# Two transformer layers: gated FFNs around a mixer with two attention branches

A Trainium2 kernel in Tile, and a series of changes to it. Each change is traced through the code, then its result is given.

The kernel runs two layers of FFN, mixer and FFN over 256 tokens; large products are three fp32r matmuls on high and low halves (`mm3`), and weight pieces are loaded by DMA and split on ScalarE and VectorE. The code sets its own order: every `mm3` calls `tick`, which advances `clock`, runs due deferred closures through `flush`, splits a weight part when one is due and, on every third or fifth tick, calls `side_step` to resume the attention generator. Attention jobs have three stages: s1 writes scores and P, s2_ transposes P into pT, s3 multiplies by V. Large tiles take one of fifteen `s4` slots and return it with `drop`; many smaller ones share the `s2` slots, and PSUM has the tags `tr`, `sc`, `a0` and `a1` with two banks each. Semaphores follow tile accesses, while flags and `side_until` decide when the main code may use what attention produced.

## The inputs

The reference program's inputs, by name, type and shape:

~~~text
x: float32 [1, 256, 1024]
ffn1_norm: float32 [2, 1024]
ffn1_wg: float32 [2, 1024, 2816]
ffn1_wu: float32 [2, 1024, 2816]
ffn1_wd: float32 [2, 2816, 1024]
mix_norm: float32 [2, 1024]
w_in: float32 [2, 1024, 4888]
cmpk_pos: float32 [2, 32, 64]
cmpk_w1: float32 [2, 2048, 128]
cmpk_w2: float32 [2, 128, 64]
cmpv_pos: float32 [2, 32, 64]
cmpv_w1: float32 [2, 2048, 128]
cmpv_w2: float32 [2, 128, 64]
w_branch_nsa: float32 [2, 512, 1024]
w_branch_moba: float32 [2, 512, 1024]
w_out: float32 [2, 1024, 1024]
ffn2_norm: float32 [2, 1024]
ffn2_wg: float32 [2, 1024, 2816]
ffn2_wu: float32 [2, 1024, 2816]
ffn2_wd: float32 [2, 2816, 1024]
final_norm: float32 [1024]
~~~

## The kernel

This version passes the check below.

~~~python
from contextlib import ExitStack
import numpy as np
import concourse.bass as bass
import concourse.tile as tile
from concourse import mybir
from concourse._compat import with_exitstack
F32 = mybir.dt.float32
F32R = mybir.dt.float32r
BF16 = mybir.dt.bfloat16
AF = mybir.ActivationFunctionType
OP = mybir.AluOpType
AX = mybir.AxisListType
S, D, L, F = 256, 1024, 2, 2816
HD, NH, G = 64, 8, 2
NT = S // 128
KD = D // 128
NF = F // 256
CMP_LEN, CMP_STRIDE, CMP_HIDDEN = 32, 16, 128
NC_ = S // CMP_STRIDE - 1
EPS, NEG, TINY = 1e-6, -1e30, 1e-30
THETA = 10000.0
CONSTS = ("ident", "rope", "ropec", "cneg", "cok", "causal", "hmask", "sel")
NORMS = ("ffn1_norm", "mix_norm", "ffn2_norm")
C_Q, C_G, C_KV2, C_QB, C_KB, C_VB, C_GA = 0, 512, 920, 1304, 1816, 2328, 2840
WIDTH = {C_G: 408, C_KV2: 384}
ORDER = [C_Q, C_KV2, C_G, C_GA, None, C_GA + 512, C_QB, C_KB, C_VB, C_GA + 1024, C_GA + 1536]
EVERY = 3
SIDE = 3
PAIR = 5
AD = 10
ST = (1, 4)
def constants():
    f = np.float32
    inv = (f(THETA) ** (-np.arange(0, HD, 2, dtype=f) / f(HD))).astype(f)
    def table(pos):
        a = pos.astype(f)[:, None] * inv[None, :]
        c, s = np.cos(a).astype(f), np.sin(a).astype(f)
        return np.concatenate([c, c, -s, s], axis=1)
    t = np.arange(S)
    rope = table(t).reshape(NT, 128, 2 * HD).transpose(1, 0, 2)
    end = np.arange(NC_) * CMP_STRIDE + CMP_LEN - 1
    ropec = np.zeros((64, 2 * HD), f)
    for g in range(G):
        ropec[32 * g:32 * g + NC_] = table(end)
    ok = np.zeros((S, 16), bool)
    ok[:, :NC_] = end[None, :] <= t[:, None]
    ok = ok.reshape(NT, 128, 16).transpose(1, 0, 2)
    causal = np.where(np.arange(128)[None, :] <= np.arange(128)[:, None], f(0), f(NEG))
    hmask = (np.arange(128)[:, None] // 16 == np.arange(NH)[None, :]).astype(f)
    sel = np.zeros((2, 2, 32, 2, 32), f)
    for j in range(2):
        sel[j, :, np.arange(32), j, np.arange(32)] = 1
    sel = sel.reshape(128, 2, 32)
    return {
        "rope": np.ascontiguousarray(rope),
        "ropec": ropec,
        "cneg": np.ascontiguousarray(np.where(ok, f(0), f(NEG))),
        "cok": np.ascontiguousarray(ok.astype(f)),
        "causal": causal,
        "hmask": hmask,
        "sel": sel,
        "ident": np.eye(128, dtype=f),
    }
@with_exitstack
def hybrid_kernel(ctx: ExitStack, tc: tile.TileContext, T, out):
    nc = tc.nc
    PS = bass.MemoryType.PSUM
    const = ctx.enter_context(tc.tile_pool(name="const", bufs=1))
    wp = ctx.enter_context(tc.tile_pool(name="wp", bufs=1))
    p4 = ctx.enter_context(tc.tile_pool(name="p4", bufs=1))
    p2 = ctx.enter_context(tc.tile_pool(name="p2", bufs=1))
    sm = ctx.enter_context(tc.tile_pool(name="sm", bufs=4))
    psum = ctx.enter_context(tc.tile_pool(name="psum", bufs=2, space=PS))
    ctx.enter_context(tc.manual_schedule())
    slots, held = list(range(15)), {}
    def s4(name, shape, dt=F32):
        i = slots.pop(0)
        a = p4.tile(shape, dt, name=name, tag=f"s4_{i}", bufs=1)
        held[id(a)] = i, a
        return a
    def drop(*tiles):
        slots.extend(held.pop(id(a))[0] for a in tiles)
    def hTp(name, shape, dt):
        return p4.tile(shape, dt, name=name, tag="hT", bufs=4)
    def s2(name, shape, dt=F32):
        return p2.tile(shape, dt, name=name, tag="s2", bufs=4)
    def bank(tag, name, shape):
        return psum.tile(shape, F32, name=name, tag=tag)
    clock = [0]
    later = []
    side = {"gen": None, "need": None, "every": SIDE}
    flags = set()
    def defer(n, fn):
        later.append((clock[0] + n, fn))
        later.sort(key=lambda e: e[0])
    def flush(ahead=0):
        while later and later[0][0] <= clock[0] + ahead:
            later.pop(0)[1]()
    def side_step():
        if side["gen"] is None or (side["need"] and side["need"] not in flags):
            return False
        try:
            side["need"] = next(side["gen"])
        except StopIteration:
            side["gen"] = None
        return True
    def side_until(flag):
        while flag not in flags:
            assert side_step(), flag
            flush(1)
    def mm3(ps, x, w, start, stop):
        nc.tensor.matmul(ps, x[0], w[0], start=start, stop=False)
        nc.tensor.matmul(ps, x[0], w[1], start=False, stop=False)
        nc.tensor.matmul(ps, x[1], w[0], start=False, stop=stop)
        tick()
    def tick():
        clock[0] += 1
        flush()
        split_tick()
        if clock[0] % side["every"] == 0:
            side_step()
    units, order, raws, done = [], {}, {}, {}
    def plan(key, src, shape):
        order[key] = len(units)
        units.append((src, shape))
    def plan_rows(key, w, r0, c0, k, n):
        plan(key, [w[r0:r0 + 128 * k, c0:c0 + n].rearrange("(k p) n -> p k n", p=128)], [128, k, n])
    for l in range(L):
        def plan_ffn(n):
            wg, wu, wd = T[f"ffn{n}_wg"], T[f"ffn{n}_wu"], T[f"ffn{n}_wd"]
            for f in range(F // 512):
                for nm, w in (("g", wg), ("u", wu)):
                    for h in range(2):
                        plan_rows((l, n, nm, f, h), w[l], 512 * h, 512 * f, 4, 512)
            for h in range(2):
                plan((l, n, "gu", h),
                     [w[l, 512 * h:512 * h + 512, F - 256:F].rearrange("(k p) n -> p k n", p=128) for w in (wg, wu)],
                     [128, 4, 2, 256])
            for f in range(NF):
                plan_rows((l, n, "d", f), wd[l], 256 * f, 0, 2, D)
        plan_ffn(1)
        for c0 in ORDER:
            if c0 is None:
                for a in range(2):
                    plan((l, "w1", a), [T[nm + "_w1"][l].rearrange("(h l d) n -> h d l n", h=2, d=HD)[:, :, 8 * a:8 * a + 8]
                                        for nm in ("cmpk", "cmpv")], [128, 8, 2, CMP_HIDDEN])
                continue
            for h in range(2):
                plan_rows((l, "in", c0, h), T["w_in"][l], 512 * h, c0, 4, WIDTH.get(c0, 512))
        for nm in ("w_branch_nsa", "w_branch_moba"):
            for c in range(2):
                plan_rows((l, nm, c, 0), T[nm][l], 0, 512 * c, 4, 512)
        for c in range(2):
            for h in range(2):
                plan_rows((l, "w_out", c, h), T["w_out"][l], 512 * h, 512 * c, 4, 512)
        plan_ffn(2)
    RAWS, BUFS = 3, 4
    stream = {"loaded": 0, "hi": 0, "lo": 0, "low": 0, "last": 0}
    def load_to(n):
        while stream["loaded"] < min(n, len(units)):
            i = stream["loaded"]
            src, shape = units[i]
            raws[i] = wp.tile(shape, F32, name="raw", tag="raw", bufs=RAWS)
            h = shape[1] // 2
            for a in (slice(0, h), slice(h, 2 * h)) if i < 2 else (slice(0, 2 * h),):
                for j, s in enumerate(src):
                    if len(s.shape) == 4:
                        for q in range(2):
                            nc.sync.dma_start(raws[i][64 * q:64 * q + 64, a, j], s[q, :, a])
                    else:
                        nc.sync.dma_start(raws[i][:, a, j] if len(src) > 1 else raws[i][:, a], s[:, a])
            stream["loaded"] += 1
    parts, ends = [], []
    for i, (_, shape) in enumerate(units):
        step = max(1, shape[1] // (4 if i == 0 else 2))
        parts += [(i, slice(a, a + step)) for a in range(0, shape[1], step)]
        ends.append(len(parts))
    def split_hi():
        i, a = parts[stream["hi"]]
        if i not in done:
            load_to(i + 1)
            done[i] = [wp.tile(units[i][1], F32R, name=nm, tag=nm, bufs=BUFS) for nm in ("hi", "lo")]
        nc.scalar.copy(done[i][0][:, a], raws[i][:, a])
        stream["hi"] += 1
        stream["last"] = clock[0]
    def split_lo():
        i, a = parts[stream["lo"]]
        hi, lo = done[i]
        nc.vector.tensor_sub(lo[:, a], raws[i][:, a], hi[:, a].bitcast(F32))
        stream["lo"] += 1
        if stream["lo"] == ends[i]:
            del raws[i]
            load_to(i + 1 + RAWS)
    def split_tick():
        if clock[0] - stream["last"] < EVERY:
            return
        n = stream["hi"]
        if n < ends[min(stream["low"] + BUFS, len(units)) - 1]:
            split_hi()
        if stream["lo"] < n:
            split_lo()
    def get(*keys):
        stream["low"] = order[keys[0]]
        for k in keys:
            while stream["hi"] < ends[order[k]]:
                split_hi()
            while stream["lo"] < ends[order[k]]:
                split_lo()
        return [done[order[k]] for k in keys]
    x = const.tile([128, NT, D], F32, name="x")
    K = {}
    for nm in CONSTS:
        K[nm] = const.tile(list(T[nm].shape), F32, name="c_" + nm)
    ident = K["ident"]
    nc.sync.dma_start(ident, T["ident"])
    graw = const.tile([L * KD, len(NORMS), 128], F32, name="graw")
    for j, nm in enumerate(NORMS):
        nc.scalar.dma_start(graw[:, j], T[nm].rearrange("l (k p) -> (l k) p", p=128))
    xin = T["x"][0].rearrange("(t p) d -> p t d", p=128)
    for h in range(2):
        nc.sync.dma_start(x[:, :, 512 * h:512 * h + 512], xin[:, :, 512 * h:512 * h + 512])
        if h == 0:
            load_to(1)
    load_to(RAWS)
    for nm in CONSTS[1:]:
        nc.gpsimd.dma_start(K[nm], T[nm])
    gcol = const.tile([128, len(NORMS) * L, KD], F32, name="gcol")
    def gain_columns(j):
        n = L * KD
        p = bank("tr", "pG", [128, n])
        nc.tensor.transpose(p, graw[:, j], ident[:n, :n])
        nc.vector.tensor_copy(gcol[:, j * L:j * L + L].rearrange("p a k -> p (a k)"), p)
    hk = const.tile([128, 64], F32, name="hk")
    nc.gpsimd.memset(hk, 0.0)
    hv = const.tile([128, NH, 16], F32, name="hv")
    nc.gpsimd.memset(hv, 0.0)
    kbd = const.tile([128, G, 2, 16], F32R, name="kbd")
    magic = const.tile([128, 1], F32, name="magic")
    nc.gpsimd.memset(magic, -0.5)
    ropeq = const.tile([128, NT, 2 * HD], F32, name="ropeq")
    spare = const.tile([128, 1], F32, name="spare")
    def more_constants():
        nc.vector.tensor_scalar(ropeq, K["rope"], HD ** -0.5, None, op0=OP.mult)
    class Norm:
        def __init__(self, i):
            self.g = gcol[:, i % 3 * L + i // 3] if i < 3 * L else None
            self.T = [None] * NT
            self.ss = [sm.tile([128, 3], F32, name=f"ss{t}", bufs=2) for t in range(NT)]
            self.v, self.r = [None] * NT, [None] * NT
            self.rh = [None] * NT
        def squares(self, t, c, n, i):
            sq = p2.tile([128, n], BF16, name="sq", tag="sq", bufs=1)
            nc.scalar.activation(sq, x[:, t, c:c + n], AF.Square, accum_out=self.ss[t][:, i:i + 1])
        def trans(self, t, h, wait=1):
            if h == 0:
                self.T[t] = [hTp("hT", [128, KD, 128], F32R) for _ in range(2)]
            hi, lo = self.T[t]
            p = bank("tr", "pT", [128, 4, 128])
            for k in range(4):
                f = 4 * h + k
                nc.tensor.transpose(p[:, k], x[:, t, 128 * f:128 * f + 128], ident)
            f = slice(4 * h, 4 * h + 4)
            xg = s2("xg", [128, 4, 128])
            nc.vector.tensor_mul(xg, p, self.g[:, f, None].to_broadcast([128, 4, 128]))
            nc.scalar.copy(hi[:, f], xg)
            defer(wait, lambda: nc.vector.tensor_sub(lo[:, f], xg, hi[:, f].bitcast(F32)))
        def root(self, t, n):
            v = sm.tile([128, 1], F32, name="v")
            nc.vector.tensor_scalar(v, self.ss[t][:, 0:1], 1.0 / D, EPS, op0=OP.mult, op1=OP.add)
            for i in range(1, n):
                nc.vector.scalar_tensor_tensor(v, self.ss[t][:, i:i + 1], 1.0 / D, v, op0=OP.mult, op1=OP.add)
            r = sm.tile([128, 1], F32, name="r")
            nc.gpsimd.tensor_tensor(r, v, magic, op=OP.pow)
            self.v[t], self.r[t] = v, r
        def refine(self, t):
            v, r = self.v[t], self.r[t]
            w = sm.tile([128, 1], F32, name="w")
            nc.vector.scalar_tensor_tensor(w, r, v, r, op0=OP.mult, op1=OP.mult)
            nc.vector.tensor_scalar(w, w, -0.5, 1.5, op0=OP.mult, op1=OP.add)
            nc.vector.tensor_mul(r, r, w)
            self.rh[t] = sm.tile([128, 1], F32, name="rh")
            nc.vector.tensor_scalar(self.rh[t], r, 0.5, None, op0=OP.mult)
        def lhs(self, k, t):
            return self.T[t][0][:, k], self.T[t][1][:, k]
    def transposes(pair, src):
        hi, lo = pair
        n = hi.shape[1]
        p = bank("tr", "pT", [128, n, 128])
        for k in range(n):
            nc.tensor.transpose(p[:, k], src[:, 128 * k:128 * k + 128], ident)
        nc.scalar.copy(hi, p)
        defer(1, lambda: nc.vector.tensor_sub(lo, p, hi.bitcast(F32)))
    def preload(func):
        nc.scalar.activation(spare, magic, func)
    def residual(nrm, t, h, ps, wait):
        xs = x[:, t, 512 * h:512 * h + 512]
        nc.vector.scalar_tensor_tensor(xs, ps, 0.5, xs, op0=OP.mult, op1=OP.add)
        defer(wait, lambda: nrm.trans(t, h))
        defer(wait + 1 if h else 2, lambda: nrm.squares(t, 512 * h, 512, h))
        if h == 1:
            defer(wait + 2, lambda: nrm.root(t, 2))
            defer(wait + 4, lambda: nrm.refine(t))
    def finish(nrm, g, y, t, h, ps):
        for i in range(h + 1):
            n = 512 // (h + 1)
            c = 512 * h + n * i
            xs = x[:, t, c:c + n]
            nc.vector.scalar_tensor_tensor(xs, ps[:, n * i:n * i + n], 0.5, xs, op0=OP.mult, op1=OP.add)
            nrm.squares(t, c, n, h + i)
        s = slice(512 * h, 512 * h + 512)
        if h == 1:
            nrm.root(t, 3)
        nc.vector.tensor_mul(y[:, s], x[:, t, s], g[:, s])
        if h == 1:
            nrm.refine(t)
            r = nrm.r[t]
            nc.vector.tensor_scalar(y[:, 0:512], y[:, 0:512], r, None, op0=OP.mult)
            nc.scalar.activation(y[:, s], y[:, s], AF.Copy, scale=r)
            for i, q in enumerate((nc.sync, nc.scalar)):
                s = slice(512 * i, 512 * i + 512)
                q.dma_start(out[0, 128 * t:128 * t + 128, s], y[:, s])
    def ffn(l, n, nrm):
        actT, tiles = [], []
        waiting = []
        def act_T(hl, t, a):
            waiting.append(([y[:, :, 128 * t:128 * t + 128] for y in hl], a))
            if len(waiting) == NT:
                both = waiting[:]
                waiting.clear()
                defer(AD, lambda: [transposes(*w) for w in both])
        for f in range(F // 512):
            hl = [s4("aT" + nm, [128, 4, S], F32R) for nm in "hl"]
            tiles += hl
            actT += [[y[:, k] for y in hl] for k in range(4)]
            sg = [s2("sg", [128, 512]) for _ in range(NT)]
            for nm in "gu":
                ps = [bank(f"a{t}", nm, [128, 512]) for t in range(NT)]
                steps = [(t, h) for t in range(NT) for h in range(2)] if f == 0 and nm == "g" and (l, n) != (0, 1) else \
                    [(t, h) for h in range(2) for t in range(NT)]
                for t, h in steps:
                    w = get(*((l, n, nm, f, i) for i in range(h if steps[1][1] == 0 else 0, h + 1)))[-1]
                    for k in range(4):
                        mm3(ps[t], nrm.lhs(4 * h + k, t), (w[0][:, k], w[1][:, k]), h == k == 0, h == 1 and k == 3)
                    if h == 0:
                        continue
                    if nm == "g":
                        nc.scalar.activation(sg[t], ps[t], AF.Silu, scale=nrm.r[t])
                    else:
                        nc.vector.scalar_tensor_tensor(sg[t], ps[t], nrm.r[t], sg[t], op0=OP.mult, op1=OP.mult)
                        act_T(hl, t, sg[t])
        aT = s4("aT", [128, 2, 2, S], F32R)
        tiles.append(aT)
        hl = [aT[:, j] for j in range(2)]
        actT += [[y[:, k] for y in hl] for k in range(2)]
        w = get(*((l, n, "gu", h) for h in range(2)))
        for t in range(NT):
            ps = bank(f"a{t}", "gu", [128, 2, 256])
            for k in range(KD):
                wk = w[k // 4]
                mm3(ps, nrm.lhs(k, t), (wk[0][:, k % 4], wk[1][:, k % 4]), k == 0, k == KD - 1)
            sg = s2("sg", [128, 256])
            nc.scalar.activation(sg, ps[:, 0], AF.Silu, scale=nrm.r[t])
            nc.vector.scalar_tensor_tensor(sg, ps[:, 1], nrm.r[t], sg, op0=OP.mult, op1=OP.mult)
            act_T(hl, t, sg)
        nxt = Norm(3 * l + (1 if n == 1 else 3))
        if nxt.g is None:
            g = T["final_norm"]
            gfin = s4("gfin", [128, D])
            nc.sync.dma_start(gfin, bass.AP(tensor=g.tensor, offset=g.offset, ap=[[0, 128], [1, D]]))
            ys = [s4("y", [128, D]) for _ in range(NT)]
        else:
            preload(AF.Exp)
        TAIL = 2
        ps = [[bank(f"a{t}", "dn", [128, 512]) for _ in range(2)] for t in range(NT)]
        def some(f, t, h):
            w = get(*((l, n, "d", i) for i in range(min(f, NF - TAIL), f + 1)))[-1]
            s = slice(512 * h, 512 * h + 512)
            for c in range(2):
                lhs = [y[:, 128 * t:128 * t + 128] for y in actT[2 * f + c]]
                mm3(ps[t][h], lhs, (w[0][:, c, s], w[1][:, c, s]), f == c == 0, f == NF - 1 and c == 1)
        for f in range(NF - TAIL):
            for t in range(NT):
                for h in range(2):
                    some(f, t, h)
        for t in range(NT):
            for h in range(2):
                for f in range(NF - TAIL, NF):
                    some(f, t, h)
                if nxt.g is None:
                    finish(nxt, gfin, ys[t], t, h, ps[t][h])
                else:
                    residual(nxt, t, h, ps[t][h], 4 + t)
        drop(*tiles)
        return nxt
    def rope(dst, ps, r, t, n, tab, split):
        C = tab[:, t, None, 0:HD].to_broadcast([128, n, HD])
        t1 = s2("rt1", [128, n, HD])
        nc.vector.scalar_tensor_tensor(t1, ps, r, C, op0=OP.mult, op1=OP.mult)
        t2 = s2("rt2", [128, n, HD])
        for a, b in ((0, 32), (32, 0)):
            Sn = tab[:, t, None, HD + a:HD + a + 32].to_broadcast([128, n, 32])
            nc.vector.scalar_tensor_tensor(t2[:, :, a:a + 32], ps[:, :, b:b + 32], r, Sn, op0=OP.mult, op1=OP.mult)
        if split:
            nc.vector.tensor_add(t1, t1, t2)
            nc.scalar.copy(dst[:, :, 0], t1)
            defer(1, lambda: nc.vector.tensor_sub(dst[:, :, 1], t1, dst[:, :, 0].bitcast(F32)))
        else:
            nc.vector.tensor_add(dst, t1[:, :, None, :].to_broadcast([128, n, 2, HD]),
                                 t2[:, :, None, :].to_broadcast([128, n, 2, HD]))
    def mixer(l, nrm):
        w2, pos = {}, {}
        praw = {}
        for j, nm in enumerate(("cmpk", "cmpv")):
            w2[j] = sm.tile([128, HD], F32, name=f"w2{j}", bufs=1)
            praw[j] = sm.tile([16, 2, HD], F32, name=f"pos{j}", bufs=1)
            pos[j] = sm.tile([128, 16], F32, name=f"posT{j}", bufs=1)
        def load_small():
            for j, nm in enumerate(("cmpk", "cmpv")):
                nc.sync.dma_start(praw[j], T[nm + "_pos"][l].rearrange("(h l) d -> l h d", h=2))
                nc.sync.dma_start(w2[j], T[nm + "_w2"][l])
        def project(key, lhs, nk, n, cb):
            w = get(*(key + (h,) for h in range(nk // 4)))
            for t in range(NT):
                ps = bank("a0", "pr", [128, n])
                for k in range(nk):
                    wk = w[k // 4]
                    mm3(ps, lhs(k, t), (wk[0][:, k % 4], wk[1][:, k % 4]), k == 0, k == nk - 1)
                cb(t, ps)
        def project_in(c0, cb, flag=None):
            project((l, "in", c0), nrm.lhs, KD, WIDTH.get(c0, 512), cb)
            defer(2, lambda: flags.add((l, flag)))
        gate = sm.tile([128, NT, NH, 3], F32, name="gate", bufs=2)
        kcd = s4("kcd", [128, NT, 2, G, 2, HD])
        ksd = s4("ksd", [128, NT, 2, G, 2, HD])
        vv = p2.tile([128, NT, 2, G * HD], F32, name="vv", tag="vv", bufs=1)
        qa = [s4("qa", [128, NH, 2, HD], F32R) for _ in range(NT)]
        X2 = [s4("X2", [128, 8, 2, 2, G, 16], F32R) for _ in range(2)]
        for a in range(2):
            nc.gpsimd.memset(X2[a].rearrange("p i j u g c -> p (i j u g) c")[:, :, NC_:].bitcast(F32), 0.0)
        def queries_T(src, d):
            for t in range(NT):
                d.append(s4("qT", [128, NH, 128], F32R))
                for a in range(0, NH, 4):
                    p = bank("tr", "pQ", [128, 4, 128])
                    for i in range(4):
                        nc.tensor.transpose(p[:, i], src[t][:, a + i].rearrange("p u d -> p (u d)").bitcast(F32), ident)
                    nc.scalar.copy(d[t][:, a:a + 4], p)
                drop(src[t])
                yield None
        def keys_T(src, pairs, hi, lo):
            for a in range(pairs):
                p = bank("tr", "pK2", [128, 2, S])
                for i in range(2):
                    for t in range(NT):
                        nc.tensor.transpose(p[:, i, 128 * t:128 * t + 128],
                                            src(t, 2 * a + i).rearrange("p u d -> p (u d)"), ident)
                h = hi(a)
                nc.scalar.copy(h, p)
                defer(1, lambda a=a, h=h, p=p: nc.vector.tensor_sub(lo(a), p, h.bitcast(F32)))
                if a % 2:
                    yield None
        def halves(hl, a, flag):
            for t in range(NT):
                pair = hl[0][:, t], hl[1][:, t]
                transposes(pair, a[:, t].rearrange("p h d -> p (h d)"))
                if t == NT - 1:
                    flags.add((l, flag))
                yield None
        def scaled(name, o, coef):
            a = s2(name, [128, NH, HD])
            nc.vector.tensor_mul(a, o, coef[:, :, None].to_broadcast([128, NH, HD]))
            return a
        def weights_of(s, gt):
            c = sm.tile([128, NH], F32, name="cf")
            nc.vector.tensor_scalar(c, s, TINY, None, op0=OP.max)
            nc.vector.reciprocal(c, c)
            if gt is not None:
                if len(gt.shape) == 3:
                    c2 = c.rearrange("p (h j) -> p h j", j=2)
                    nc.vector.tensor_mul(c2, c2, gt)
                else:
                    nc.vector.tensor_mul(c, c, gt)
            return c
        def positions():
            for j in range(2):
                pp = bank("tr", "pP", [128, 16])
                nc.tensor.transpose(pp, praw[j].rearrange("l h d -> l (h d)"), ident[:16, :16])
                nc.scalar.copy(pos[j], pp)
        vbd = [None]
        def compress():
            for j in range(2):
                p = bank("tr", "pK", [128, G, S])
                for g in range(G):
                    for t in range(NT):
                        nc.tensor.transpose(p[:, g, 128 * t:128 * t + 128],
                                            kcd[:, t, j, g].rearrange("p u d -> p (u d)"), ident)
                x2 = s2("x2", [128, 16, G, 16])
                pv = p.rearrange("p g (c i) -> p i g c", i=16)
                for h in range(2):
                    r = slice(64 * h, 64 * h + 64)
                    nc.vector.tensor_add(x2[r, :, :, 0:NC_], pv[r, :, :, h:h + NC_],
                                         pos[j][r, :, None, None].to_broadcast([64, 16, G, NC_]))
                for a in range(2):
                    src = x2[:, 8 * a:8 * a + 8, :, 0:NC_]
                    hi, lo = (X2[a][:, :, j, u, :, 0:NC_] for u in range(2))
                    nc.scalar.copy(hi, src)
                    nc.vector.tensor_sub(lo, src, hi.bitcast(F32))
                if j == 1:
                    flags.add((l, "X2"))
                    drop(kcd)
                yield None
        def compress_more():
            hx, th = [], []
            for j in range(2):
                hp = bank("sc", "hp", [128, G, 16])
                nc.tensor.matmul(hp.rearrange("p g c -> p (g c)"), HH[:, j], K["sel"][:, j], start=True, stop=True)
                hp = hp[:, :, 0:NC_]
                hx.append(sm.tile([128, G, NC_], F32, name="hx", bufs=2))
                nc.scalar.copy(hx[j], hp)
                y = sm.tile([128, G, NC_], F32, name="hy", bufs=1)
                nc.vector.tensor_mul(y, hx[j], hx[j])
                nc.vector.tensor_scalar(y, y, 0.044715, 1.0, op0=OP.mult, op1=OP.add)
                nc.vector.tensor_mul(y, y, hx[j])
                th.append(sm.tile([128, G, NC_], F32, name="hth", bufs=2))
                nc.scalar.activation(th[j], y, AF.Tanh, scale=float(np.sqrt(2 / np.pi)))
                nc.vector.tensor_scalar(th[j], th[j], 0.5, 0.5, op0=OP.mult, op1=OP.add)
                if j == 0:
                    nc.vector.tensor_mul(hk.rearrange("p (g c) -> p g c", g=G)[:, :, 0:NC_], th[0], hx[0])
                else:
                    for g in range(G):
                        nc.vector.tensor_mul(hv[:, 4 * g:4 * g + 4, 0:NC_],
                                             th[1][:, g, None, :].to_broadcast([128, 4, NC_]),
                                             hx[1][:, g, None, :].to_broadcast([128, 4, NC_]))
                yield None
            cp = bank("sc", "cp", [64, HD])
            nc.tensor.matmul(cp, hk, w2[0], start=True, stop=True)
            t1 = sm.tile([64, HD], F32, name="ct1", bufs=1)
            nc.vector.tensor_mul(t1, cp, K["ropec"][:, 0:HD])
            t2 = sm.tile([64, HD], F32, name="ct2", bufs=1)
            for a, b in ((0, 32), (32, 0)):
                nc.vector.tensor_mul(t2[:, a:a + 32], cp[:, b:b + 32], K["ropec"][:, HD + a:HD + a + 32])
            kc2 = sm.tile([64, 2, HD], F32, name="kc2", bufs=1)
            nc.vector.tensor_add(kc2, t1[:, None, :].to_broadcast([64, 2, HD]), t2[:, None, :].to_broadcast([64, 2, HD]))
            cp = bank("sc", "cp", [128, HD])
            nc.tensor.matmul(cp, hv.rearrange("p h c -> p (h c)"), w2[1], start=True, stop=True)
            vbd[0] = p2.tile([128, NH, HD], F32, name="vbd", tag="vbd", bufs=1)
            nc.vector.tensor_mul(vbd[0], cp[:, None, :].to_broadcast([128, NH, HD]),
                                 K["hmask"][:, :, None].to_broadcast([128, NH, HD]))
            yield None
            kp = bank("tr", "kp", [128, G, 32])
            nc.tensor.transpose(kp.rearrange("p g c -> p (g c)"), kc2.rearrange("p u d -> p (u d)"), ident[:64, :64])
            nc.scalar.copy(kbd[:, :, 0], kp[:, :, 0:16])
            nc.vector.tensor_sub(kbd[:, :, 1], kp[:, :, 0:16], kbd[:, :, 0].bitcast(F32))
        HH = sm.tile([128, 2, CMP_HIDDEN], F32, name="HH", bufs=1)
        def hidden():
            side_until((l, "X2"))
            w = get(*((l, "w1", a) for a in range(2)))
            ps = bank("a0", "hh", [128, 2, CMP_HIDDEN])
            for i in range(16):
                for u in range(2):
                    nc.tensor.matmul(ps, X2[i // 8][:, i % 8].rearrange("p j u g c -> p (j u g c)"), w[i // 8][u][:, i % 8],
                                     start=i == u == 0, stop=i == 15 and u == 1)
                if i % 2:
                    tick()
            nc.scalar.copy(HH, ps)
            drop(*X2)
            flags.add((l, "HH"))
        def attend_all(jobs):
            pairs = [jobs[i:i + 2] for i in range(0, len(jobs), 2)] + [[]] * 3
            side["every"] = PAIR
            for i in range(len(pairs)):
                for j in pairs[i - 2]:
                    j[2]()
                for a in range(2):
                    for d in (1, 0):
                        for j in pairs[i - d][a:a + 1]:
                            j[d]()
                if i == len(pairs) - 1:
                    side["every"] = SIDE
                yield None
        def compressed(t, qT, dst):
            st = {}
            def s1():
                sp = bank("sc", "cs", [128, NH, 2, 16])
                for h in range(NH):
                    nc.tensor.matmul(sp[:, h], qT[t][:, h], kbd[:, h // 4], start=True, stop=True)
                s = sm.tile([128, NH, 16], F32, name="cs1", bufs=2)
                nc.vector.tensor_add(s, sp[:, :, 0], K["cneg"][:, t, None, :].to_broadcast([128, NH, 16]))
                nc.vector.tensor_add(s, s, sp[:, :, 1])
                m = sm.tile([128, NH], F32, name="cm")
                nc.vector.tensor_reduce(m, s, axis=AX.X, op=OP.max)
                nc.vector.tensor_sub(s, s, m[:, :, None].to_broadcast([128, NH, 16]))
                nc.scalar.activation(s, s, AF.Exp)
                nc.vector.tensor_mul(s, s, K["cok"][:, t, None, :].to_broadcast([128, NH, 16]))
                su = sm.tile([128, NH], F32, name="csu")
                nc.vector.tensor_reduce(su, s, axis=AX.X, op=OP.add)
                st["s"], st["c"] = s, weights_of(su, gate[:, t, :, 0])
            def s2_():
                pt = bank("tr", "cpt", [128, 128])
                nc.tensor.transpose(pt, st["s"].rearrange("p h c -> p (h c)"), ident)
                st["pT"] = sm.tile([128, 128], F32, name="cpT", bufs=2)
                nc.scalar.copy(st["pT"], pt)
            def s3():
                o = bank("a1", "co", [128, NH, HD])
                nc.tensor.matmul(o, st["pT"], vbd[0], start=True, stop=True)
                nc.gpsimd.tensor_add(dst, dst, scaled("aC", o, st["c"]))
            return s1, s2_, s3
        def attend(t, heads, nj, qT, kT, v, finish):
            nk = t + 1
            per = 4 // nk
            items = [(h, j) for h in heads for j in range(nj)]
            O = {}
            for i0 in range(0, len(items), per):
                some = items[i0:i0 + per]
                st = {}
                def s1(i0=i0, some=some, st=st):
                    if i0 == 0:
                        O["su"] = sm.tile([128, NH], F32, name="su")
                    sp = bank("sc", "s", [128, per, 128 * nk])
                    for i in range(0, per, nj):
                        h = some[i][0]
                        for u in range(2):
                            nc.tensor.matmul(sp[:, i:i + nj], qT[t][:, h], kT(h, u, 128 * nk), start=u == 0, stop=u == 1)
                    own = sp[:, :, 128 * t:128 * t + 128]
                    nc.vector.tensor_add(own, own, K["causal"][:, None, :].to_broadcast([128, per, 128]))
                    m = sm.tile([128, per], F32, name="m")
                    nc.vector.tensor_reduce(m, sp, axis=AX.X, op=OP.max, negate=True)
                    P = p2.tile([128, per, nk, 128], F32, name="P", tag="P", bufs=2)
                    for i in range(per):
                        nc.scalar.activation(P[:, i].rearrange("p a b -> p (a b)"), sp[:, i], AF.Exp,
                                             bias=m[:, i:i + 1], accum_out=O["su"][:, i0 + i:i0 + i + 1])
                    st["P"] = P
                def s2_(st=st):
                    pt = bank("tr", "pt", [128, per * nk, 128])
                    for i in range(per):
                        for c in range(nk):
                            nc.tensor.transpose(pt[:, i * nk + c], st["P"][:, i, c], ident)
                    st["pT"] = p2.tile([128, per * nk, 128], F32, name="pT", tag="pT", bufs=2)
                    nc.scalar.copy(st["pT"], pt)
                def s3(i0=i0, some=some, st=st):
                    if i0 == 0:
                        O["o"] = bank("a1", "o", [128, NH, HD])
                    for i, (h, j) in enumerate(some):
                        for c in range(nk):
                            nc.tensor.matmul(O["o"][:, i0 + i], st["pT"][:, i * nk + c], v(h, c, j),
                                             start=c == 0, stop=c == nk - 1)
                    if i0 + per == len(items):
                        finish(O["o"], O["su"])
                yield s1, s2_, s3
        qb, kb, vb = [], [], []
        def attention():
            yield from compress()
            yield (l, "KV2")
            ks = [s4("ksT", [128, G, 2, S], F32R) for _ in range(2)]
            qaT = []
            yield from keys_T(lambda t, i: ksd[:, t, i % 2, i // 2], G, lambda g: ks[0][:, g], lambda g: ks[1][:, g])
            drop(ksd)
            yield (l, "Q")
            yield from queries_T(qa, qaT)
            yield (l, "HH")
            yield from compress_more()
            A = s4("A", [128, NT, NH, HD])
            jobs = []
            for t in range(NT):
                for g in range(G):
                    hs = slice(4 * g, 4 * g + 4)
                    def fin(o, su, t=t, hs=hs):
                        a = scaled("aS", o, weights_of(su, gate[:, t, hs, 1:3])).rearrange("p (h j) d -> p h j d", j=2)
                        nc.gpsimd.tensor_add(A[:, t, hs], a[:, :, 0], a[:, :, 1])
                    jobs += attend(t, range(4 * g, 4 * g + 4), 2, qaT, lambda h, u, n: ks[u][:, h // 4, :, 0:n],
                                   lambda h, c, j: vv[:, c, j, HD * (h // 4):HD * (h // 4) + HD], fin)
            jobs += [compressed(t, qaT, A[:, t]) for t in range(NT)]
            yield from attend_all(jobs)
            drop(*ks, *qaT)
            sA.extend(s4("s" + nm, [128, NT, 4, 128], F32R) for nm in "hl")
            yield from halves(sA, A, "sA")
            drop(A)
            yield (l, "KB")
            qbT = []
            kbT = [[], []]
            def half(u, a):
                if a % 2 == 0:
                    kbT[u].append(s4("kbT", [128, 4, S], F32R))
                return kbT[u][a // 2][:, a % 2 * 2:a % 2 * 2 + 2]
            yield from queries_T(qb, qbT)
            yield from keys_T(lambda t, i: kb[t][:, i], NH // 2, lambda a: half(0, a), lambda a: half(1, a))
            drop(*kb)
            yield (l, "VB")
            B = s4("B", [128, NT, NH, HD])
            jobs = []
            for t in range(NT):
                def fin(o, su, t=t):
                    c = weights_of(su, None)
                    nc.vector.tensor_mul(B[:, t], o, c[:, :, None].to_broadcast([128, NH, HD]))
                jobs += attend(t, range(NH), 1, qbT, lambda h, u, n: kbT[u][h // 4][:, h % 4:h % 4 + 1, 0:n],
                               lambda h, c, j: vb[0][:, c, h], fin)
            yield from attend_all(jobs)
            drop(*qbT, *kbT[0], *kbT[1], *vb)
            sB.extend(s4("s" + nm, [128, NT, 4, 128], F32R) for nm in "hl")
            yield from halves(sB, B, "sB")
            drop(B)
        sA, sB = [], []
        def cb_g(t, ps):
            nc.scalar.activation(gate[:, t], ps[:, 0:24].rearrange("p (h r) -> p h r", r=3), AF.Tanh, scale=nrm.rh[t])
            nc.vector.tensor_scalar(gate[:, t], gate[:, t], 0.5, 0.5, op0=OP.mult, op1=OP.add)
            src = ps[:, 24:280].rearrange("p (j g d) -> p (j g) d", j=2, g=G)
            nc.scalar.activation(kcd[:, t].rearrange("p j g u d -> p (j g) u d"),
                                 src[:, :, None, :].to_broadcast([128, 2 * G, 2, HD]), AF.Copy, scale=nrm.r[t])
            rope(ksd[:, t, 0], ps[:, 280:408].rearrange("p (g d) -> p g d", g=G), nrm.r[t], t, G, K["rope"], False)
        def cb_kv2(t, ps):
            nc.scalar.activation(vv[:, t, 0], ps[:, 0:128], AF.Copy, scale=nrm.r[t])
            nc.scalar.activation(vv[:, t, 1], ps[:, 256:384], AF.Copy, scale=nrm.r[t])
            rope(ksd[:, t, 1], ps[:, 128:256].rearrange("p (g d) -> p g d", g=G), nrm.r[t], t, G, K["rope"], False)
        def cb_rope(d, tab, split):
            return lambda t, ps: rope(d(t), ps.rearrange("p (h d) -> p h d", d=HD), nrm.r[t], t, NH, tab, split)
        side["gen"], side["need"] = attention(), (l, "G")
        load_small()
        gts = {}
        for c0 in ORDER:
            if c0 is None:
                hidden()
            elif c0 >= C_GA:
                j, h = divmod(c0 - C_GA, 1024)
                if j not in gts:
                    gts[j] = [s4("gt", [128, D]) for _ in range(NT)]
                project_in(c0, lambda t, ps: nc.scalar.activation(gts[j][t][:, h:h + 512], ps, AF.Tanh, scale=nrm.rh[t]))
            elif c0 == C_G:
                project_in(c0, cb_g)
                positions()
                flags.add((l, "G"))
            elif c0 == C_KV2:
                project_in(c0, cb_kv2, "KV2")
            elif c0 == C_Q:
                project_in(c0, cb_rope(lambda t: qa[t], ropeq, True), "Q")
            elif c0 == C_QB:
                qb.extend(s4("qb", [128, NH, 2, HD], F32R) for _ in range(NT))
                project_in(c0, cb_rope(lambda t: qb[t], ropeq, True))
            elif c0 == C_KB:
                kb.extend(s4("kb", [128, NH, 2, HD]) for _ in range(NT))
                project_in(c0, cb_rope(lambda t: kb[t], K["rope"], False), "KB")
            else:
                vb.append(s4("vb", [128, NT, NH, HD]))
                project_in(c0, lambda t, ps: nc.scalar.activation(vb[0][:, t], ps.rearrange("p (h d) -> p h d", d=HD),
                                                                  AF.Copy, scale=nrm.r[t]), "VB")
        mT = [[hTp("mT", [128, KD, 128], F32R) for _ in range(2)] for _ in range(NT)]
        for j, (nm, sT) in enumerate((("w_branch_nsa", sA), ("w_branch_moba", sB))):
            side_until((l, ("sA", "sB")[j]))
            if j == 1:
                preload(AF.Silu)
            for h in range(2):
                s = slice(512 * h, 512 * h + 512)
                def cb(t, ps):
                    g = gts[j][t][:, s]
                    nc.vector.scalar_tensor_tensor(g, g, 1.0, ps, op0=OP.add, op1=OP.mult)
                    if j == 1:
                        m = gts[0][t][:, s]
                        nc.vector.tensor_add(m, m, g)
                        defer(5, lambda h=h: transposes([y[:, 4 * h:4 * h + 4] for y in mT[t]], m))
                project((l, nm, h), lambda k, t: (sT[0][:, t, k], sT[1][:, t, k]), 4, 512, cb)
        nxt = Norm(3 * l + 2)
        for h in range(2):
            project((l, "w_out", h), lambda k, t: (mT[t][0][:, k], mT[t][1][:, k]), KD, 512,
                    lambda t, ps: residual(nxt, t, h, ps, 4 + t if h else 17))
        drop(*sA, *sB, *gts[0], *gts[1])
        return nxt
    gain_columns(0)
    nrm = Norm(0)
    for t in range(NT):
        nrm.trans(t, 0, 0)
        split_hi()
        flush()
        split_lo()
        defer(ST[t], lambda t=t: nrm.trans(t, 1))
    for t in range(NT):
        for h in range(2):
            defer(7 + h, lambda t=t, h=h: nrm.squares(t, 512 * h, 512, h))
        defer(9, lambda t=t: nrm.root(t, 2))
        defer(10, lambda t=t: nrm.refine(t))
    for j in range(1, len(NORMS)):
        defer(14 + j, lambda j=j: gain_columns(j))
    defer(17, more_constants)
    for l in range(L):
        nrm = ffn(l, 1, nrm)
        nrm = mixer(l, nrm)
        nrm = ffn(l, 2, nrm)
_INS = ["x", "ffn1_norm", "ffn1_wg", "ffn1_wu", "ffn1_wd", "mix_norm", "w_in", "cmpk_pos", "cmpk_w1", "cmpk_w2",
        "cmpv_pos", "cmpv_w1", "cmpv_w2", "w_branch_nsa", "w_branch_moba", "w_out", "ffn2_norm", "ffn2_wg",
        "ffn2_wu", "ffn2_wd", "final_norm"]
def kernel(**inputs):
    import concourse.bacc as _bacc
    import concourse.tile as _tile
    from concourse.bass_utils import run_bass_kernel_spmd as _run
    nc = _bacc.Bacc("TRN2", target_bir_lowering=False, num_devices=1)
    arrays, T = {}, {}
    given = {n: np.ascontiguousarray(inputs[n]) for n in _INS}
    for n, a in {**given, **constants()}.items():
        arrays[f"in_{n}"] = a
        T[n] = nc.dram_tensor(f"in_{n}", a.shape, mybir.dt.from_np(a.dtype), kind="ExternalInput").ap()
    out = nc.dram_tensor("out_0", (1, S, D), F32, kind="ExternalOutput").ap()
    with _tile.TileContext(nc) as tc:
        hybrid_kernel(tc, T, out)
    r = _run(nc, [arrays], core_ids=[0])
    return r.results[0]["out_0"]
~~~

## The check

Each version is built for the chip and then run in the instruction-level simulator with its race detector on. The run must end, and the outputs must be finite and agree with the reference within bounds. A version can fail by a data race (a PSUM bank conflict among them), a semaphore race, a deadlock, NaN or inf, wrong values, a read of memory that it has not written, or a refusal by the build. The simulator fills memory that was never written with NaN and refuses most reads of bytes that still belong to an earlier tile. Tile gives a tile its slot at its first write; tiles of one tag take their slots in the order in which the code first writes them, while other ready work may be reordered; a deadlock over slots is found when the kernel is built.

## Change 1, to the kernel above

~~~diff
--- before.py
+++ after.py
@@ -669,7 +669,7 @@
                         nc.gpsimd.tensor_add(A[:, t, hs], a[:, :, 0], a[:, :, 1])
                     jobs += attend(t, range(4 * g, 4 * g + 4), 2, qaT, lambda h, u, n: ks[u][:, h // 4, :, 0:n],
                                    lambda h, c, j: vv[:, c, j, HD * (h // 4):HD * (h // 4) + HD], fin)
-            jobs += [compressed(t, qaT, A[:, t]) for t in range(NT)]
+                jobs.append(compressed(t, qaT, A[:, t]))
             yield from attend_all(jobs)
             drop(*ks, *qaT)
             sA.extend(s4("s" + nm, [128, NT, 4, 128], F32R) for nm in "hl")
~~~

The change appends each compressed job right after the attend jobs of its own t, rather than adding both compressed jobs at the end of the list. Two things are to be checked: whether both fin writes of A[:, t] come before the add in compressed's s3, and whether the slots of P, pT, cf and bank a1 suffice when attend_all pairs a compressed job with an attend job.

`attend_all` calls `j[2]()` for the pairs in list order. The groups give four attend jobs (a0 to a3) for t = 0 and eight (b0 to b7) for t = 1, so the pairs are (a0, a1), (a2, a3), (c0, b0), (b1, b2), (b3, b4), (b5, b6), (b7, c1). `fin` runs in s3 of a1 and a3 for t = 0, and of b3 and b7 for t = 1. c0 and c1 stand behind them, so both head halves of `A[:, t]` are written before the add reads them.

At each position of a pair, s2_ of the earlier job runs before s1 of the new one. A P is therefore transposed before the second later P is written: b0 follows s2_ of a2, b2 follows s2_ of b0. A step writes at most two pT, and the next step begins by reading them.

The cf of c0 or c1 lives two steps, in which one `fin` writes one more: two of four slots. In a1 each O ends in `fin` before the next O or co is first written, so two banks suffice.

Verdict: it passes the check.

Result: the version passed the check.

## Change 2, to the kernel above

~~~diff
--- before.py
+++ after.py
@@ -635,7 +635,7 @@
                     for i in range(per):
                         for c in range(nk):
                             nc.tensor.transpose(pt[:, i * nk + c], st["P"][:, i, c], ident)
-                    st["pT"] = p2.tile([128, per * nk, 128], F32, name="pT", tag="pT", bufs=2)
+                    st["pT"] = s2("pT", [128, per * nk, 128])
                     nc.scalar.copy(st["pT"], pt)
                 def s3(i0=i0, some=some, st=st):
                     if i0 == 0:
~~~

The change takes the pT tile of attend from the four-slot s2 ring instead of its own two-slot tag. Two things are to be checked: whether each pT is read by the matmuls of s3 before the code writes a fourth later s2 tile, and whether rope's rt1 is read by its deferred tensor_sub before a pT takes its slot.

A pair's two pT are written by the s2_ calls of one step, and the next step begins with `for j in pairs[i - 2]:`, which reads both. Groups have two jobs for t = 0 and four for t = 1, so each ends on the second job of a pair, and `fin` writes aS only after both reads. Steps are at most `PAIR = 5` ticks apart and rope callbacks eight, so at most one rt1 and rt2 fall between. The first pT of a pair has three later s2 tiles before its read (the other pT, rt1, rt2), the second has two. Compressed jobs use cpT, and the B jobs run beside callbacks that write no s2 tile.

`rope` queues the read of rt1 with `defer(1, ...)`. Its callback runs after a `tick()` has returned, and the next tick calls `flush()` before `side_step()`. Only rt2 is written between rt1 and its `tensor_sub`, so no pT can come first. A pT is 4 x 128 floats, 2 KB like the other s2 tiles; four slots hold two pT, rt1 and rt2.

Verdict: it passes the check.

Result: the version passed the check.

## Change 3, to the kernel above

~~~diff
--- before.py
+++ after.py
@@ -625,7 +625,7 @@
                     nc.vector.tensor_add(own, own, K["causal"][:, None, :].to_broadcast([128, per, 128]))
                     m = sm.tile([128, per], F32, name="m")
                     nc.vector.tensor_reduce(m, sp, axis=AX.X, op=OP.max, negate=True)
-                    P = p2.tile([128, per, nk, 128], F32, name="P", tag="P", bufs=2)
+                    P = s2("P", [128, per, nk, 128])
                     for i in range(per):
                         nc.scalar.activation(P[:, i].rearrange("p a b -> p (a b)"), sp[:, i], AF.Exp,
                                              bias=m[:, i:i + 1], accum_out=O["su"][:, i0 + i:i0 + i + 1])
~~~

The change takes the P tile of attend from the four-slot s2 ring instead of its own two-slot tag. Two things are to be checked: whether rope's rt1 is read by its deferred tensor_sub before a P takes its slot, and whether s2_ transposes each P before the code writes a fourth later s2 tile, counting rt1, rt2 and aS.

With `split`, `rope` queues the read of rt1 by `defer(1, ...)`. The callback runs after a `tick()` has returned, and the next tick calls `flush()` before `side_step()`. Only rt2 is written between rt1 and its `tensor_sub`, so no P comes before that read.

A pair's two P are written in one step and transposed in the next, after that step's s3 calls. Steps are at most five ticks apart and rope callbacks eight, so one rope at most lies between. In layer 0, steps run at ticks 365 and 370 and a rope follows tick 368: after the first P come the second P, rt1, rt2, and then aS from `fin`, a fourth later tile ahead of the transpose.

A first write draws a slot from the free pool, to which a tile's slot returns after its last access. When aS is written, rt1 and rt2 have been read, so only the two P are held. The peak is during the rope: two P, rt1, rt2, four of four. The aC tiles come when no P is unread, and the B jobs meet no other s2 tile.

Verdict: it passes the check.

Result: the version passed the check.

## Change 4, on top of change 3

~~~diff
--- before.py
+++ after.py
@@ -26,7 +26,6 @@
 ORDER = [C_Q, C_KV2, C_G, C_GA, None, C_GA + 512, C_QB, C_KB, C_VB, C_GA + 1024, C_GA + 1536]
 EVERY = 3
 SIDE = 3
-PAIR = 5
 AD = 10
 ST = (1, 4)
 def constants():
@@ -83,7 +82,7 @@
     def hTp(name, shape, dt):
         return p4.tile(shape, dt, name=name, tag="hT", bufs=4)
     def s2(name, shape, dt=F32):
-        return p2.tile(shape, dt, name=name, tag="s2", bufs=4)
+        return p2.tile(shape, dt, name=name, tag="s2", bufs=7)
     def bank(tag, name, shape):
         return psum.tile(shape, F32, name=name, tag=tag)
     clock = [0]
@@ -321,13 +320,8 @@
                 q.dma_start(out[0, 128 * t:128 * t + 128, s], y[:, s])
     def ffn(l, n, nrm):
         actT, tiles = [], []
-        waiting = []
         def act_T(hl, t, a):
-            waiting.append(([y[:, :, 128 * t:128 * t + 128] for y in hl], a))
-            if len(waiting) == NT:
-                both = waiting[:]
-                waiting.clear()
-                defer(AD, lambda: [transposes(*w) for w in both])
+            defer(AD, lambda: transposes([y[:, :, 128 * t:128 * t + 128] for y in hl], a))
         for f in range(F // 512):
             hl = [s4("aT" + nm, [128, 4, S], F32R) for nm in "hl"]
             tiles += hl
@@ -566,17 +560,11 @@
             drop(*X2)
             flags.add((l, "HH"))
         def attend_all(jobs):
-            pairs = [jobs[i:i + 2] for i in range(0, len(jobs), 2)] + [[]] * 3
-            side["every"] = PAIR
-            for i in range(len(pairs)):
-                for j in pairs[i - 2]:
-                    j[2]()
-                for a in range(2):
-                    for d in (1, 0):
-                        for j in pairs[i - d][a:a + 1]:
-                            j[d]()
-                if i == len(pairs) - 1:
-                    side["every"] = SIDE
+            S_ = [list(j) for j in jobs]
+            for i in range(len(S_) + 2):
+                for d in range(3):
+                    if 0 <= i - d < len(S_):
+                        S_[i - d][d]()
                 yield None
         def compressed(t, qT, dst):
             st = {}
@@ -635,7 +623,7 @@
                     for i in range(per):
                         for c in range(nk):
                             nc.tensor.transpose(pt[:, i * nk + c], st["P"][:, i, c], ident)
-                    st["pT"] = p2.tile([128, per * nk, 128], F32, name="pT", tag="pT", bufs=2)
+                    st["pT"] = s2("pT", [128, per * nk, 128])
                     nc.scalar.copy(st["pT"], pt)
                 def s3(i0=i0, some=some, st=st):
                     if i0 == 0:
@@ -669,7 +657,7 @@
                         nc.gpsimd.tensor_add(A[:, t, hs], a[:, :, 0], a[:, :, 1])
                     jobs += attend(t, range(4 * g, 4 * g + 4), 2, qaT, lambda h, u, n: ks[u][:, h // 4, :, 0:n],
                                    lambda h, c, j: vv[:, c, j, HD * (h // 4):HD * (h // 4) + HD], fin)
-            jobs += [compressed(t, qaT, A[:, t]) for t in range(NT)]
+                jobs.append(compressed(t, qaT, A[:, t]))
             yield from attend_all(jobs)
             drop(*ks, *qaT)
             sA.extend(s4("s" + nm, [128, NT, 4, 128], F32R) for nm in "hl")
~~~

The change steps attention one job at a time every SIDE ticks, moves pT into an s2 ring of seven, defers each act_T transpose separately and places each compressed job after its t. Two things are to be checked: whether every P, pT and sg is read before a seventh later s2 tile is written, and whether the larger ring still fits in SBUF.

Step n runs s1 of job n (writes P), s2_ of job n-1 (reads its P, writes pT) and s3 of job n-2 (reads its pT, may write aS or aC). Steps are `SIDE` = 3 ticks apart and rope callbacks eight, so a gap holds at most one rt1 and rt2. After a P come the previous job's pT, aS, rt1, rt2 and the next P before its read: five. After a pT come aS, rt1, rt2, a P and the next pT: five. Neither reaches seven. In `ffn`, sg[0] and sg[1] are finished at ticks 28 and 32 of a 32-tick round, and their transposes run ten ticks later, at ticks 6 and 10 of the next. The next sg is written at tick 12, or at tick 8 in the gu part, so each sg sees at most one later tile.

Seven slots of 2 KB are 14 KB, and p2 with sq, vv and vbd is 19 KB. const takes about 15 KB, wp 88, p4 76 and sm 8: about 206 KB, inside the ≈208 KiB usable that the Trainium skill's SBUF page gives.

Verdict: it passes the check.

Result: the version passed the check.

## Change 5, on top of change 4

~~~diff
--- before.py
+++ after.py
@@ -92,8 +92,8 @@
     def defer(n, fn):
         later.append((clock[0] + n, fn))
         later.sort(key=lambda e: e[0])
-    def flush(ahead=0):
-        while later and later[0][0] <= clock[0] + ahead:
+    def flush():
+        while later and later[0][0] <= clock[0]:
             later.pop(0)[1]()
     def side_step():
         if side["gen"] is None or (side["need"] and side["need"] not in flags):
@@ -106,7 +106,6 @@
     def side_until(flag):
         while flag not in flags:
             assert side_step(), flag
-            flush(1)
     def mm3(ps, x, w, start, stop):
         nc.tensor.matmul(ps, x[0], w[0], start=start, stop=False)
         nc.tensor.matmul(ps, x[0], w[1], start=False, stop=False)
@@ -439,8 +438,9 @@
                     for i in range(4):
                         nc.tensor.transpose(p[:, i], src[t][:, a + i].rearrange("p u d -> p (u d)").bitcast(F32), ident)
                     nc.scalar.copy(d[t][:, a:a + 4], p)
-                drop(src[t])
-                yield None
+                    if a + 4 == NH:
+                        drop(src[t])
+                    yield None
         def keys_T(src, pairs, hi, lo):
             for a in range(pairs):
                 p = bank("tr", "pK2", [128, 2, S])
@@ -451,8 +451,7 @@
                 h = hi(a)
                 nc.scalar.copy(h, p)
                 defer(1, lambda a=a, h=h, p=p: nc.vector.tensor_sub(lo(a), p, h.bitcast(F32)))
-                if a % 2:
-                    yield None
+                yield None
         def halves(hl, a, flag):
             for t in range(NT):
                 pair = hl[0][:, t], hl[1][:, t]
~~~

The change removes the flush from side_until and the ahead argument, and makes queries_T and keys_T yield after every bank. Two things are to be checked: whether at most two tr tiles await a deferred tensor_sub while side_until steps without ticks, and whether the deferred lo parts of sA and sB are written before project's first mm3 reads them.

From the flag "G" to the flag "sB", attention takes 52 side steps: compress 2, KV2 1, keys 2, Q 1, queries 4, HH 1, compress_more 3, attend 16, halves 2, KB 1, queries 4, keys 4, VB 1, attend 8, halves 2. In layer 0, "G" is set at tick 312 and `w_branch_moba` is reached at tick 448. Multiples of three in between, 315 to 447, number 45. The last seven steps run inside `side_until`: five attend steps, whose pt is copied at once, and two of `halves`, each leaving one `tr` tile for its `tensor_sub`. That is two of two banks, so the first place holds.

sA was flagged at tick 408 and its subtractions ran on ticks. For sB both are due at clock 449, and `side_until` leaves the clock at 448 without flushing. Fourteen `s4` slots were held before `drop(*qbT, *kbT[0], *kbT[1], *vb)`; sh takes the one free slot, and sl takes the first one dropped, that of qbT[0], a qT. The third matmul of the first `mm3` reads sl before `tick()`. Those bytes are not yet written as sl and still belong to the qT.

Verdict: it reads memory that it has not written, or goes out of bounds.

Result: the version read memory that it had not written, or went out of bounds.

~~~text
RuntimeError: Attempt to read data for sbuf tensor sl_3124 (id: 429) accessed memory that's potentially conflicting with
  - qT_2752 (line 77, id: 381)
~~~

## Change 6, on top of change 4

~~~diff
--- before.py
+++ after.py
@@ -92,8 +92,8 @@
     def defer(n, fn):
         later.append((clock[0] + n, fn))
         later.sort(key=lambda e: e[0])
-    def flush(ahead=0):
-        while later and later[0][0] <= clock[0] + ahead:
+    def flush():
+        while later and later[0][0] <= clock[0]:
             later.pop(0)[1]()
     def side_step():
         if side["gen"] is None or (side["need"] and side["need"] not in flags):
@@ -106,7 +106,6 @@
     def side_until(flag):
         while flag not in flags:
             assert side_step(), flag
-            flush(1)
     def mm3(ps, x, w, start, stop):
         nc.tensor.matmul(ps, x[0], w[0], start=start, stop=False)
         nc.tensor.matmul(ps, x[0], w[1], start=False, stop=False)
@@ -439,8 +438,9 @@
                     for i in range(4):
                         nc.tensor.transpose(p[:, i], src[t][:, a + i].rearrange("p u d -> p (u d)").bitcast(F32), ident)
                     nc.scalar.copy(d[t][:, a:a + 4], p)
-                drop(src[t])
-                yield None
+                    if a + 4 == NH:
+                        drop(src[t])
+                    yield None
         def keys_T(src, pairs, hi, lo):
             for a in range(pairs):
                 p = bank("tr", "pK2", [128, 2, S])
~~~

The change removes the flush from side_until and the ahead argument, and makes queries_T yield after each half of the heads. Two things are to be checked: whether the deferred lo parts of sA and sB are written before project reads them, and whether the tr tiles of keys_T and halves get their deferred tensor_sub before side_until steps need those banks again.

From "G" to "sB", attention takes 49 side steps: compress 2, KV2 1, keys 1, Q 1, queries 4, HH 1, compress_more 3, attend 16, halves 2, KB 1, queries 4, keys 2, VB 1, attend 8, halves 2. In layer 0, "G" is set at tick 312 and `w_branch_moba` is reached at 448, with 45 multiples of three between. sA is flagged at 405 and its subtractions run on ticks. For sB four steps remain for `side_until`: two of attend and both of `halves`. Each `transposes` defers `tensor_sub(lo, ...)` to clock 449, but the loop has no flush and the clock stays at 448.

Before `drop(*qbT, *kbT[0], *kbT[1], *vb)`, fourteen of fifteen `s4` slots are held. sh takes the free one, and sl takes the first returned, that of qbT[0], a qT. The first `mm3` of moba issues its third matmul on `x[1]`, which is sl, before its `tick()`. It reads bytes that still belong to the qT.

The `tr` banks hold: each keys_T step leaves two tiles, read on the next tick, and in `side_until` only the two `halves` tiles wait, two of two.

Verdict: it reads memory that it has not written, or goes out of bounds.

Result: the version read memory that it had not written, or went out of bounds.

~~~text
RuntimeError: Attempt to read data for sbuf tensor sl_3124 (id: 429) accessed memory that's potentially conflicting with
  - qT_2740 (line 77, id: 380)
~~~

## Change 7, on top of change 4

~~~diff
--- before.py
+++ after.py
@@ -451,8 +451,7 @@
                 h = hi(a)
                 nc.scalar.copy(h, p)
                 defer(1, lambda a=a, h=h, p=p: nc.vector.tensor_sub(lo(a), p, h.bitcast(F32)))
-                if a % 2:
-                    yield None
+                yield None
         def halves(hl, a, flag):
             for t in range(NT):
                 pair = hl[0][:, t], hl[1][:, t]
~~~

The change makes keys_T yield after every pair of heads instead of after every second pair, which adds side steps to attention. Two things are to be checked: whether s4's fifteen slots cover all tiles held at once when later attention steps shift against project, and whether each P and pT in s2 is read before a seventh later s2 tile under that shift.

During the first attend, gts[0] holds 2 `s4` slots, ks 2, qaT 2, A 1, qb 2, kb 2 and vb 1: 12, and gts[1] could raise that to 14. The generator drops ks, qaT and A, and each qb as its qT is made, before it transposes kb. Then gts hold 4, sA 2, qbT 2, kb 2 and vb 1: 11. The second `keys_T` adds four kbT, each lo one in the deferred call on the next tick: 15 of 15. `drop(*kb)` comes before B and leaves 13, and B makes 14. The generator's order fixes these counts, so later steps do not raise them.

Steps stay three ticks apart and rope callbacks eight. After a P come pT, aS or aC, rt1, rt2 and the next P before its transpose: five. After a pT come aS or aC, rt1, rt2, a P and a pT: five, below seven.

The way to "sB" has 48 steps and 45 fall on ticks, so three run in `side_until`: one attend step and both `halves`. `flush(1)` after each runs subtractions due one tick ahead, so sl is written before `project` reads it.

Verdict: it passes the check.

Result: the version passed the check.
